# A change to a kernel

A Trainium2 kernel in Tile. Each change is traced through the code before it is run; then its result is given, and at the end why.

## The inputs

From the reference program:

~~~python
D_MODEL = 1024
BATCH = 1
SEQ = 512
DEPTH = 1
N_HEADS = 8
HEAD_DIM = 64
V_DIM = 2 * HEAD_DIM
QK_WIDTH = N_HEADS * 2 * HEAD_DIM
ATTN_WIDTH = N_HEADS * V_DIM
LRU_WIDTH = D_MODEL
LRU_BLOCKS = 8
LRU_BLOCK = LRU_WIDTH // LRU_BLOCKS
CONV_WIDTH = 4
LRU_C = 8.0
D_FF = 4 * D_MODEL
N_BUCKETS = 32
MAX_DISTANCE = 128
Q_BLOCK = 128
EPS = 1e-6
IN_WIDTH = 3 * QK_WIDTH // 2 * 0 + QK_WIDTH + QK_WIDTH + ATTN_WIDTH + 2 * LRU_WIDTH + 2 * D_MODEL
kernel_name = 'hybrid_diffattn_rglru_gated_block'
_drawn_inputs = setup_inputs
def setup_inputs(seed: int = 0) -> dict:
    key = jax.random.key(seed)
    ks = jax.random.split(key, 24)
    f32 = jnp.float32
    nrm = lambda k, shape, scale: jax.random.normal(k, shape, f32) * scale
    gain = lambda k, shape: 1.0 + 0.05 * jax.random.normal(k, shape, f32)
    x = jax.random.normal(ks[0], (BATCH, SEQ, D_MODEL), f32)
    u = jax.random.uniform(ks[15], (DEPTH, LRU_WIDTH), f32, minval=0.9, maxval=0.999)
    a0 = u ** (1.0 / LRU_C)
    lru_lambda = jnp.log(a0) - jnp.log1p(-a0)
    return {
        'x': x,
        'norm_mix_g': gain(ks[1], (DEPTH, D_MODEL)),
        'w_in': nrm(ks[2], (DEPTH, D_MODEL, IN_WIDTH), D_MODEL ** -0.5),
        'q_norm_g': gain(ks[3], (DEPTH, HEAD_DIM)),
        'k_norm_g': gain(ks[4], (DEPTH, HEAD_DIM)),
        'lambda_q1': nrm(ks[5], (DEPTH, HEAD_DIM), 0.1),
        'lambda_k1': nrm(ks[6], (DEPTH, HEAD_DIM), 0.1),
        'lambda_q2': nrm(ks[7], (DEPTH, HEAD_DIM), 0.1),
        'lambda_k2': nrm(ks[8], (DEPTH, HEAD_DIM), 0.1),
        'subln_g': gain(ks[9], (DEPTH, V_DIM)),
        'conv_w': nrm(ks[10], (DEPTH, CONV_WIDTH, LRU_WIDTH), CONV_WIDTH ** -0.5),
        'conv_b': nrm(ks[11], (DEPTH, LRU_WIDTH), 0.02),
        'w_rg_a': nrm(ks[12], (DEPTH, LRU_BLOCKS, LRU_BLOCK, LRU_BLOCK), LRU_BLOCK ** -0.5),
        'b_rg_a': nrm(ks[13], (DEPTH, LRU_BLOCKS, LRU_BLOCK), 0.02),
        'w_rg_x': nrm(ks[14], (DEPTH, LRU_BLOCKS, LRU_BLOCK, LRU_BLOCK), LRU_BLOCK ** -0.5),
        'b_rg_x': nrm(ks[16], (DEPTH, LRU_BLOCKS, LRU_BLOCK), 0.02),
        'lru_lambda': lru_lambda,
        'w_proj_attn': nrm(ks[17], (DEPTH, ATTN_WIDTH, D_MODEL), ATTN_WIDTH ** -0.5),
        'w_proj_rnn': nrm(ks[18], (DEPTH, LRU_WIDTH, D_MODEL), LRU_WIDTH ** -0.5),
        'w_out': nrm(ks[19], (DEPTH, D_MODEL, D_MODEL), D_MODEL ** -0.5),
        'norm_mlp_g': gain(ks[20], (DEPTH, D_MODEL)),
        'w_up': nrm(ks[21], (DEPTH, D_MODEL, D_FF), D_MODEL ** -0.5),
        'w_down': nrm(ks[22], (DEPTH, D_FF, D_MODEL), D_FF ** -0.5),
        'rel_bias': nrm(ks[23], (N_BUCKETS, N_HEADS), 0.5),
    }
def setup_inputs(seed=0):
    import zlib
    import numpy as np
    out = dict(_drawn_inputs(seed))
    spreads = {}
    factors = {'k_norm_g': 2.701, 'lambda_q1': 64.0, 'lambda_k2': 3.396, 'b_rg_a': 64.0, 'b_rg_x': 39.255}
    for name, (base, spread) in spreads.items():
        noise = np.random.default_rng([zlib.crc32(name.encode()), seed]).standard_normal(out[name].shape)
        drawn = base * np.exp(spread * noise) if base else spread * noise
        out[name] = __import__('jax').numpy.asarray(drawn.astype(out[name].dtype))
    for name, factor in factors.items():
        out[name] = (out[name] * factor).astype(out[name].dtype)
    return out
~~~

## The kernel

This version passes the check below. Parts that the changes do not touch are left out, as marked.

~~~python
import math
from contextlib import ExitStack
import numpy as np
import concourse.bass as bass
import concourse.tile as tile
from concourse import mybir
from concourse.masks import make_identity
from concourse._compat import with_exitstack
F32 = mybir.dt.float32
F32R = mybir.dt.float32r
I32 = mybir.dt.int32
AF = mybir.ActivationFunctionType
ALU = mybir.AluOpType
AX = mybir.AxisListType
ORDER = mybir.DependencyInfo(mybir.DependencyClass.NoSync, mybir.DependencyReason.DATA)
P = 128
S = 512
DM = 1024
NT = S // P
KT = DM // P
NH = 8
DFF = 4096
EPS = 1e-6
LAMBDA_INIT = 0.8 - 0.6 * math.exp(0.0)
NBUCKET = 32
TW = 640
MASKED = -1e30
C_CW, C_CB, C_BA, C_BX, C_LM, C_QG, C_KG, C_SG, C_G1, C_G2 = 0, 32, 40, 48, 56, 64, 65, 66, 67, 75
NSM = 83
@with_exitstack
def tile_block(ctx: ExitStack, tc: tile.TileContext, x, w_in, w_rga, w_rgx, w_pa, w_pr, w_o,
               w_up, w_dn, rel_bias, smalls, lamv, onehot, out):
    nc = tc.nc
    cp = ctx.enter_context(tc.tile_pool(name="cp", bufs=1))
    dp = ctx.enter_context(tc.tile_pool(name="dp", bufs=1, space=bass.MemoryType.DRAM))
    wp = ctx.enter_context(tc.tile_pool(name="wp", bufs=3))
    hp = ctx.enter_context(tc.tile_pool(name="hp", bufs=1))
    sm = ctx.enter_context(tc.tile_pool(name="sm", bufs=4))
    es_ps = ExitStack()
    def psum_pool(name):
        es_ps.close()
        return es_ps.enter_context(tc.tile_pool(name=name, bufs=1, space=bass.MemoryType.PSUM, reuse_waits="tile"))
# ... lines 43 to 45 left out
    class InOrder:
        def __init__(self, engine):
            self.engine = engine
        def __getattr__(self, op):
            f = getattr(self.engine, op)
            def go(*a, **k):
                ins = f(*a, **k)
                i = ins.ins if hasattr(ins, "ins") else ins
                if self.engine in last:
                    tc.add_manual_dep(i, last[self.engine], ORDER, reason="order")
                last[self.engine] = i.name
                return ins
            return go
    V, A, G, T = InOrder(nc.vector), InOrder(nc.scalar), InOrder(nc.gpsimd), nc.tensor
    def psum(tag):
        return pp.tile([P, 512], F32, tag=tag, name=tag, bufs=nb[tag])
    slots = [4]
    class Weights:
        def __init__(self, ahead, raws):
            self.reqs, self.raw, self.units = [], [], []
            self.pos, self.done, self.ahead, self.raws = 0, 0, ahead, raws
        def cols(self, w, c0, k0=0, n=KT):
            for k0 in range(k0, k0 + n, 4):
                self.reqs.append((w[k0 * P:(k0 + 4) * P, c0:c0 + 256], 4))
            return self
        def fetch(self):
            while len(self.raw) < min(len(self.reqs), len(self.units) + self.raws):
                src, a = self.reqs[len(self.raw)]
                raw = wp.tile([P, a, 1024 // a], F32, tag="wraw", name="wraw", bufs=2)
                nc.sync.dma_start(raw, src.rearrange("(k p) c -> p k c", p=P))
                self.raw.append(raw)
        def cast(self, pool=None):
            assert pool or slots[0] > 0
            slots[0] -= 0 if pool else 1
            self.fetch()
            n = len(self.units)
            raw, a = self.raw[n], self.reqs[n][1]
            hi, lo = ((pool or wp).tile([P, a, 1024 // a], F32R, tag=t, name=t, bufs=2 if pool else 4) for t in ("whi", "wlo"))
            A.copy(hi, raw)
            V.tensor_tensor(out=lo, in0=raw, in1=hi.bitcast(F32), op=ALU.subtract)
            self.raw[n] = None
            self.units.append((hi, lo))
            self.fetch()
        def pump(self):
            if slots[0] > 0 and len(self.units) < min(len(self.reqs), self.pos + self.ahead):
                self.cast()
        def get(self):
            if len(self.units) == self.pos:
                self.cast()
            self.pos += 1
            return self.units[self.pos - 1]
        def free(self):
            slots[0] += 1
    def mm3(o, l, r, first, last):
        T.matmul(o, l[0], r[0], start=first, stop=False)
        T.matmul(o, l[0], r[1], start=False, stop=False)
        T.matmul(o, l[1], r[0], start=False, stop=last)
    def split(hi, lo, src, scale=None):
        if scale is None:
            A.copy(hi, src)
            V.tensor_tensor(out=lo, in0=src, in1=hi.bitcast(F32), op=ALU.subtract)
        else:
            A.activation(hi, src, AF.Copy, scale=scale)
            V.scalar_tensor_tensor(out=lo, in0=src, scalar=scale, in1=hi.bitcast(F32), op0=ALU.mult, op1=ALU.subtract)
    def cols_proj(ws, acts, done, by_col=False, nu=2):
        kn = 4 * nu
        going.append(1)
        if by_col:
            us, ps = [ws.get() for _ in range(nu)], []
            for c in range(2):
                cs = slice(c * P, (c + 1) * P)
                ps.append(psum("acc"))
                for k in range(kn):
                    hi, lo = us[k // 4]
                    mm3(ps[c], (hi[:, k % 4, cs], lo[:, k % 4, cs]), acts(k), k == 0, k == kn - 1)
                    if k % 4 == 3:
                        if c == 1:
                            ws.free()
                        else:
                            ws.pump()
                        if c + k == kn:
                            done(ps)
                            going.pop()
                        yield 2.6
            return
        ps = [psum("acc"), psum("acc")]
        for u in range(nu):
            hi, lo = ws.get()
            for k in range(4):
                kk = 4 * u + k
                r = acts(kk)
                for c in range(2):
                    cs = slice(c * P, (c + 1) * P)
                    mm3(ps[c], (hi[:, k, cs], lo[:, k, cs]), r, kk == 0, kk == kn - 1)
                if k == 3:
                    ws.free()
                if kk == kn - 1:
                    done(ps)
                    going.pop()
                ws.pump()
                yield 1.3
    def run(g):
        for _ in g:
            pass
    owed, going = [0.0], []
    def fill_in(filler, amount):
        owed[0] += amount
        while owed[0] > 0:
            got = next(filler, None)
            if got is None:
                owed[0] = 0.0
                break
            owed[0] -= got
    def chain(*gs):
        for g in gs:
            yield from g
    ident = cp.tile([P, P], F32, name="ident")
    make_identity(nc, ident)
    ones = cp.tile([P, 1], F32, name="ones")
    G.memset(ones, 1.0)
    warm = cp.tile([P, 1], F32, name="warm")
    A.activation(warm, ones, AF.Tanh)
    mhalf = cp.tile([P, 16], F32, name="mhalf")
    G.memset(mhalf, -0.5)
    def rstd_of(dst, ss, n, width):
        t = sm.tile([P, width], F32, tag="ms", name="ms")
        V.tensor_scalar(out=t, in0=ss, scalar1=1.0 / n, scalar2=EPS, op0=ALU.mult, op1=ALU.add)
        G.tensor_tensor(out=dst, in0=t, in1=mhalf[:, :width], op=ALU.pow)
    hT = [hp.tile([P, KT, S], F32R, tag=f"hT{j}", name=f"hT{j}") for j in range(2)]
    smt = cp.tile([P, NSM], F32, name="smt")
    def h_act(k):
        return hT[0][:, k, :], hT[1][:, k, :]
    def h_tok(k, t):
        ts = slice(t * P, (t + 1) * P)
        return hT[0][:, k, ts], hT[1][:, k, ts]
    def tok_proj(bank, ws, t):
        b = bank[:, 256 * (t % 2):256 * (t % 2) + 256]
        for k in range(KT):
            w = ws[k // 4]
            mm3(b, h_tok(k, t), (w[0][:, k % 4, :], w[1][:, k % 4, :]), k == 0, k == KT - 1)
            if t == NT - 1 and k % 4 == 3:
                wa.free()
        wa.pump()
    OQ, OK_, OV, OX, OG, OGA, OGR = (j * DM for j in range(7))
# ... lines 190 to 209 left out
    actp = es_act.enter_context(tc.tile_pool(name="actp", bufs=16, side="right", reuse_waits="tile"))
    def unit(name, dt=F32R):
        return actp.tile([P, 2, S], dt, tag="unit", name=name)
    def gate_out(dst, j, ps, rb=None):
        u = unit("gate", F32)
        for c in range(2):
            src = ps[c]
            if rb is not None:
                src = u[:, c, :]
                V.tensor_tensor(out=src, in0=ps[c], in1=rb, op=ALU.mult)
            A.activation(u[:, c, :], src, AF.Tanh, scale=0.5)
            dst[2 * j + c] = u[:, c, :]
    with tc.tile_pool(name="p1", bufs=1) as p1:
        on = p1.tile([P, P], F32, name="on")
        G.memset(on, 1.0)
        zero = p1.tile([P, 256], F32R, name="zero")
# ... lines 226 to 229 left out
        ssq = p1.tile([P, S], F32, name="ssq")
        xT = p1.tile([P, KT, S], F32, name="xT")
        hu = [p1.tile([P, KT, S], F32R, name=f"hu{z}", tag=f"hu{z}") for z in range(2)]
        raws = [[(wp if u else p1).tile([P, 4, 256], F32, name="wraw", tag="wraw", bufs=2) for u in range(2)] for z in range(2)]
# ... lines 234 to 242 left out
        ws = [[[wp.tile([P, 4, 256], F32R, tag=t, name=t, bufs=4) for t in ("whi", "wlo")] for u in range(2)] for z in range(2)]
        ps = [[psum("at"), psum("at")] for z in range(2)]
        for k0, k1 in pieces:
            u, kk = k0 // 4, slice(k0 % 4, (k1 - 1) % 4 + 1)
            for k in range(k0, k1):
                split(hu[0][:, k, :], hu[1][:, k, :], xT[:, k, :], smt[:, C_G1 + k:C_G1 + k + 1])
                if k == k0:
                    for z in range(2):
                        split(ws[z][u][0][:, kk, :], ws[z][u][1][:, kk, :], raws[z][u][:, kk, :])
            for k in range(k0, k1):
                sq = ssq if k == 0 else p1.tile([P, S], F32, tag="sq", name="sq", bufs=2)
# ... lines 254 to 256 left out
        def two(k):
            for z in range(2):
                for c in range(2):
                    w = ws[z][k // 4]
                    cs = slice(c * P, (c + 1) * P)
                    mm3(ps[z][c], (w[0][:, k % 4, cs], w[1][:, k % 4, cs]), (hu[0][:, k, :], hu[1][:, k, :]), k == 0, k == KT - 1)
        for k in range(5):
            two(k)
        slots[0] = 2
        wa.cast()
        pr = psum("at")
        for t in range(NT):
            T.matmul(pr[:, t:t + 1], ssq[:, t * P:(t + 1) * P], ones, start=True, stop=True)
        rs = sm.tile([P, NT], F32, tag="rs4", name="rs4")
        rstd_of(rs, pr[:, :NT], DM, NT)
        dg = p1.tile([P, S], F32, name="dg", tag="sq", bufs=2)
        for t in range(NT):
            A.activation(dg[:, t * P:(t + 1) * P], ident, AF.Copy, scale=rs[:, t:t + 1])
        two(5)
        wa.cast()
        rb = p1.tile([P, S], F32, name="rb")
        gu = cols_proj(wa, lambda k: (hu[0][:, k, :], hu[1][:, k, :]), lambda ps: gate_out(tga, 2, ps, rb))
        pb = psum("acc")
        T.matmul(pb, on, dg, start=True, stop=True)
# ... lines 281 to 284 left out
        for k in range(KT + 1):
            if k < KT:
                (G if k % 3 == 1 else V).tensor_tensor(out=xT[:, k, :], in0=xT[:, k, :], in1=rb, op=ALU.mult)
            if k > 0:
                split(hT[0][:, k - 1, :], hT[1][:, k - 1, :], xT[:, k - 1, :], smt[:, C_G1 + k - 1:C_G1 + k])
                next(gu)
        wa.pump()
        for z in range(2):
            gate_out(tga, z, ps[z], rb)
    qg = cp.tile([P, 1], F32, name="qg")
    V.tensor_scalar(out=qg, in0=smt[:, C_QG:C_QG + 1], scalar1=0.125, scalar2=None, op0=ALU.mult)
    kg = smt[:, C_KG:C_KG + 1]
    sg = cp.tile([P, 1], F32, name="sg")
    V.tensor_scalar(out=sg, in0=smt[:, C_SG:C_SG + 1], scalar1=1.0 - LAMBDA_INIT, scalar2=None, op0=ALU.mult)
    hb = cp.tile([P, 16], F32, name="hb")
    V.tensor_scalar(out=hb, in0=smt[:, C_BA:C_BA + 16], scalar1=0.5, scalar2=None, op0=ALU.mult)
    lneg = cp.tile([P, 1], F32, name="lneg")
    sp = cp.tile([P, 2, KT], F32, name="sp")
    tdram = dp.tile([NH, TW], F32, name="tdram")
    trep = [dp.tile([1, P * TW], F32, name=f"trep{h}", tag=f"trep{h}") for h in range(NH)]
    rdram = dp.tile([NH, S], F32, name="rdram")
    es_at = ExitStack()
    wk = es_at.enter_context(tc.tile_pool(name="wk", bufs=1, reuse_waits="tile"))
    toep = [wk.tile([P, S], F32, tag=f"toep{h}", name=f"toep{h}") for h in range(NH)]
    PT = []
    for half in range(2):
        PT.append([wk.tile([P, 2 + 2 * half, 256], F32R, name=f"pt{half}{z}", tag=f"pt{half}{z}") for z in range(2)])
        for z in range(2):
            G.memset(PT[half][z][:, 1 + 2 * half, 0:P].bitcast(F32), 0.0)
    def work(name):
        return wk.tile([P, S], F32, tag="pe", name=name, bufs=5)
    def bias_table():
        parts = ((0, 512), (512, 128))
        ohs = []
        for c0, n in parts:
            o = work("oh")
            nc.sync.dma_start(o[:64, :n], onehot[:, c0:c0 + n])
            ohs.append(o)
        rb = sm.tile([64, 32], F32, name="rbt", tag="rbt", bufs=1)
        G.memset(rb, 0.0)
# ... lines 325 to 340 left out
    def lam_diff(lt):
        lv = lt[:, :256].rearrange("p (a b c) -> p a b c", a=2, b=2)
        pv = lt[:, 256:384].rearrange("p (a c) -> p a c", a=2)
        V.tensor_tensor(out=pv, in0=lv[:, :, 0, :], in1=lv[:, :, 1, :], op=ALU.mult)
        t2 = lambda n: sm.tile([P, 2], F32, name=n, tag=n, bufs=1)
        ls, le = t2("ls"), t2("le")
        V.tensor_reduce(out=ls, in_=pv, axis=AX.X, op=ALU.add)
        A.activation(le, ls, AF.Exp)
        V.scalar_tensor_tensor(out=lneg, in0=le[:, 1:2], scalar=-LAMBDA_INIT, in1=le[:, 0:1], op0=ALU.add, op1=ALU.subtract)
    def softplus():
        lam = smt[:, C_LM:C_LM + KT]
        t8 = lambda n: sm.tile([P, KT], F32, name=n, tag=n, bufs=1)
        ab, e, den, s, s2, po, tmp, mx = (t8(n) for n in ("ab", "e", "den", "s", "s2", "po", "tmp", "mxl"))
        V.tensor_scalar(out=mx, in0=lam, scalar1=-1.0, scalar2=0.0, op0=ALU.mult, op1=ALU.max)
        V.memset(po, 1.0 / 17.0)
        A.activation(ab, lam, AF.Abs)
        A.activation(e, ab, AF.Exp, scale=-1.0)
        yield
        V.tensor_scalar(out=den, in0=e, scalar1=2.0, scalar2=None, op0=ALU.add)
# ... lines 360 to 362 left out
        V.tensor_tensor(out=s, in0=e, in1=tmp, op=ALU.mult)
        yield
        V.tensor_tensor(out=s2, in0=s, in1=s, op=ALU.mult)
        yield
        for j in range(7, -1, -1):
            V.tensor_tensor(out=tmp, in0=po, in1=s2, op=ALU.mult)
            yield
            V.tensor_scalar(out=po, in0=tmp, scalar1=1.0 / (2 * j + 1), scalar2=None, op0=ALU.add)
            yield
        V.tensor_tensor(out=tmp, in0=po, in1=s, op=ALU.mult)
        yield
        V.scalar_tensor_tensor(out=den, in0=tmp, scalar=2.0, in1=mx, op0=ALU.mult, op1=ALU.add)
        yield
        V.tensor_scalar(out=sp[:, 0, :], in0=den, scalar1=-4.0, scalar2=None, op0=ALU.mult)
        V.tensor_scalar(out=sp[:, 1, :], in0=den, scalar1=2.0, scalar2=None, op0=ALU.mult)
        yield
    def qkv_pair(j, qk, v):
        def proj(o, bank):
            ws = [wa.get(), wa.get()]
            for t in range(NT):
                if t % 2 == 0:
                    bank.append(psum("acc"))
                tok_proj(bank[t // 2], ws, t)
                yield 2.6
        def normed_a(b, qn):
            n = wk.tile([P, S], F32, tag="qn", name="qn", bufs=4)
            A.activation(n, b, AF.Square)
            ss = sm.tile([P, 8], F32, tag="ss8", name="ss8")
            V.tensor_reduce(out=ss, in_=n.rearrange("p (g d) -> p g d", g=8), axis=AX.X, op=ALU.add)
            rs = sm.tile([P, 8], F32, tag="rs8", name="rs8")
            rstd_of(rs, ss, 64, 8)
            qn.append(n)
            return b, n, rs
        def normed_b(b, n, rs):
            V.tensor_tensor(out=n.rearrange("p (g d) -> p g d", g=8), in0=b.rearrange("p (g d) -> p g d", g=8),
                            in1=rs.rearrange("p (g o) -> p g o", o=1).broadcast_to([P, 8, 64]), op=ALU.mult)
        def turn(qi, qn, gsc, hh):
            ps = psum("at")
            for t in range(NT):
                c0 = 256 * (t % 2) + P * hh
                T.transpose(out=ps[:, t * P:(t + 1) * P], in_=qn[t // 2][:, c0:c0 + P], identity=ident)
            d = unit("qkT")
            split(d[:, 0, :], d[:, 1, :], ps, gsc)
            qk[hh, qi] = d
        banks = {o: [] for o in (OQ, OK_, OV)}
        qn = {o: [] for o in (OQ, OK_)}
        pend, half = [], []
        for o, qi, gsc in ((OQ, 0, qg), (OK_, 1, kg), (OV, None, None)):
            for t, cost in enumerate(proj(o, banks[o])):
                half.append(None)
                ready = half.pop(0) if len(half) > 2 else None
                if ready:
                    normed_b(*ready)
                if t % 2 == 1:
                    b = banks[o][t // 2]
                    if o != OV:
                        half[-1] = normed_a(b, qn[o])
                    else:
                        vt = wk.tile([P, 2, 2, 256], F32R, tag="v", name="v", bufs=4)
                        split(vt[:, 0], vt[:, 1], b.rearrange("p (t c) -> p t c", t=2))
                        v.append(vt)
                if pend and t >= 2:
                    turn(*pend.pop(0))
                    cost += 0.45
                yield cost
                if j == 0 and o == OV and t == 0:
                    lam_diff(lt)
                if j == 0 and o != OQ:
                    next(bt)
            if o != OV:
                pend = [(qi, qn[o], gsc, 0), (qi, qn[o], gsc, 1)]
    def attention(fills, qks, vs, pads):
        st = {}
        def place(s):
            return s // NT, s % NT
        def logits(s):
            h, i = place(s)
            qk = qks[h // 2]
            qT, kT = qk[h % 2, 0], qk[h % 2, 1]
            N = max(256, P * (i + 1))
            lg = [psum("at"), psum("at")]
            for a, (x0, y0) in enumerate(((0, 0), (0, 1), (1, 0))):
                for c in range(2):
                    r = slice(64 * c, 64 * c + 64)
                    T.matmul(lg[c][:, :N], qT[r, x0, i * P:(i + 1) * P], kT[r, y0, :N], start=a == 0, stop=a == 2)
            st[s] = lg
        def soft_a(s):
# ... lines 450 to 452 left out
            mx = sm.tile([P, 2], F32, tag="mx", name="mx")
# ... lines 454 to 457 left out
            nm = sm.tile([P, 2], F32, tag="nm", name="nm")
            V.tensor_scalar(out=nm, in0=mx, scalar1=-1.0, scalar2=None, op0=ALU.mult)
            sums = sm.tile([P, 2], F32, tag="sums", name="sums")
            for c in range(2):
                A.activation(pe[c][:, :n], pe[c][:, :n], AF.Exp, bias=nm[:, c:c + 1], accum_out=sums[:, c:c + 1])
            st[s] = pe, sums
        def soft_b(s):
            n = P * (s % NT + 1)
            pe, sums = st[s]
            rc = sm.tile([P, 2], F32, tag="rc", name="rc")
            V.reciprocal(rc, sums)
            r2 = sm.tile([P, 1], F32, tag="r2", name="r2")
            V.tensor_scalar(out=r2, in0=rc[:, 1:2], scalar1=lneg, scalar2=None, op0=ALU.mult)
            V.tensor_scalar(out=pe[0][:, :n], in0=pe[0][:, :n], scalar1=rc[:, 0:1], scalar2=None, op0=ALU.mult)
            V.scalar_tensor_tensor(out=pe[0][:, :n], in0=pe[1][:, :n], scalar=r2, in1=pe[0][:, :n], op0=ALU.mult, op1=ALU.add)
            st[s] = pe[0]
        def turn(s):
            i = s % NT
            tp = psum("at")
            for b in range(i + 1):
                T.transpose(out=tp[:, b * P:(b + 1) * P], in_=st[s][:, b * P:(b + 1) * P], identity=ident)
            tv = tp[:, :P * (i + 1)].rearrange("p (b q) -> p b q", b=i + 1)
            half, qs = i // 2, slice((i % 2) * P, (i % 2) * P + P)
            pt = PT[half]
            split(pt[0][:, :i + 1, qs], pt[1][:, :i + 1, qs], tv)
        def av(s):
            h, i = place(s)
            half = i // 2
            pt = PT[half]
            if half == 0:
                st["av", h] = psum("at")
            o = st["av", h]
            for k in range(i + 1):
                vt = vs[h // 2][k // 2]
                hh = h % 2
                mm3(o[:, 256 * half:256 * half + 256], (vt[:, 0, k % 2, P * hh:P * hh + P], vt[:, 1, k % 2, P * hh:P * hh + P]),
                    (pt[0][:, k, :], pt[1][:, k, :]), k == 0, k == i)
        def post_a(h):
            o = st["av", h]
            of = wk.tile([P, S], F32, tag="of", name="of", bufs=2)
            sq = wk.tile([P, S], F32, tag="osq", name="osq")
            A.copy(of, o)
            A.activation(sq, o, AF.Square)
            st["of", h] = of, sq
        def post_b(h):
            of, sq = st["of", h]
            ps = psum("at")
            for t in range(NT):
                T.matmul(ps[:, t:t + 1], sq[:, t * P:(t + 1) * P], ones, start=True, stop=True)
            rs = sm.tile([P, NT], F32, tag="rs4", name="rs4")
            rstd_of(rs, ps[:, :NT], P, NT)
            G.dma_start(rdram[h, :].rearrange("(t p) -> p t", p=P), rs)
        def post_c(h):
            rb_ = wk.tile([P, S], F32, tag="osq", name="rb")
            G.dma_start(rb_, rdram[h:h + 1, :].broadcast_to([P, S]))
            st["rb", h] = rb_
        def post_d(h):
            of = st["of", h][0]
            V.tensor_tensor(out=of, in0=of, in1=st["rb", h], op=ALU.mult)
            aT[h] = unit("aT")
            split(aT[h][:, 0, :], aT[h][:, 1, :], of, sg)
        acts = {}
        def at(step, f, *a):
            acts.setdefault(step, []).append((f, a))
        for s in range(NH * NT):
            h, i = place(s)
# ... lines 524 to 535 left out
        for step in sorted(acts):
# ... lines 537 to 539 left out
            if step == 30:
                wa.ahead = wa.raws = 1
            if step == 36:
                wb.fetch()
            if step % (2 * NT) == 0 and j < NH // 2:
                run(fills[j])
                owed[0] = 0.0
            for f, a in sorted(acts[step], key=lambda z: order.index(z[0])):
                f(*a)
            next(bt, None)
            next(spg, None)
            fill_in(fills[min(j + 1, NH // 2)], pads[min(j, NH // 2)])
    def rnn_chunk(j, rp):
        def w2(name, dt=F32, bufs=2):
            return rp.tile([P, S], dt, tag=name, name=name, bufs=bufs)
        graw = rp.tile([P, 2, 2, P], F32, tag="graw", name="graw")
        for z, wsrc in enumerate((w_rga, w_rgx)):
            nc.sync.dma_start(graw[:, z], wsrc[2 * j:2 * j + 2].rearrange("n e f -> e n f"))
        gw = [rp.tile([P, 2, 2, P], F32R, tag=f"gw{z}", name=f"gw{z}") for z in range(2)]
        c1 = math.sqrt(2.0 / math.pi)
        d = [dict() for _ in range(2)]
        both = range(2)
        cw = lambda tap, c: smt[:, C_CW + 8 * tap + 2 * j + c:C_CW + 8 * tap + 2 * j + c + 1]
        def conv(px):
            def head():
                split(gw[0], gw[1], graw)
                for c in both:
                    t = 2 * j + c
                    d[c]["xc"] = w2("xc")
                    A.activation(d[c]["xc"], px[c], AF.Identity, scale=cw(3, c), bias=smt[:, C_CB + t:C_CB + t + 1])
            def tap(n):
                sh = 3 - n
                for c in both:
                    xc = d[c]["xc"]
                    V.scalar_tensor_tensor(out=xc[:, sh:], in0=px[c][:, :S - sh], scalar=cw(n, c), in1=xc[:, sh:], op0=ALU.mult, op1=ALU.add)
            def tail():
                for c in both:
                    d[c]["x2"] = w2("xh", F32R), w2("xl", F32R)
                    split(*d[c]["x2"], d[c]["xc"])
            return [head] + [lambda n=n: tap(n) for n in range(3)] + [tail]
        def gelu(pg):
            def a():
                for c in both:
                    d[c]["q"] = w2("q")
                    A.activation(d[c]["q"], pg[c], AF.Square)
                for c in both:
                    V.tensor_scalar(out=d[c]["q"], in0=d[c]["q"], scalar1=0.044715 * c1, scalar2=c1, op0=ALU.mult, op1=ALU.add)
            def b():
                for c in both:
                    V.tensor_tensor(out=d[c]["q"], in0=pg[c], in1=d[c]["q"], op=ALU.mult)
                for c in both:
                    A.activation(d[c]["q"], d[c]["q"], AF.Tanh)
            def e():
                for c in both:
                    V.scalar_tensor_tensor(out=d[c]["q"], in0=d[c]["q"], scalar=1.0, in1=pg[c], op0=ALU.add, op1=ALU.mult)
            return [a, b, e]
        def gates():
            for c in both:
                t = 2 * j + c
                th = []
                for z in range(2):
# ... lines 601 to 603 left out
                    A.activation(tt, ps, AF.Tanh, scale=0.5, bias=hb[:, 8 * z + t:8 * z + t + 1])
                    th.append(tt)
                d[c]["th"] = th
                ae = d[c]["ae"] = w2("ae")
                A.activation(ae, th[0], AF.Exp, scale=sp[:, 0, t:t + 1], bias=sp[:, 0, t:t + 1])
                A.activation(th[0], th[0], AF.Tanh, scale=sp[:, 1, t:t + 1], bias=sp[:, 1, t:t + 1])
        def lru():
            def a():
                for c in both:
                    w, ae = d[c]["th"][0], d[c]["ae"]
                    V.scalar_tensor_tensor(out=w, in0=ae, scalar=1.0, in1=w, op0=ALU.add, op1=ALU.mult)
            def b():
                for c in both:
                    w, ae = d[c]["th"][0], d[c]["ae"]
                    V.scalar_tensor_tensor(out=ae, in0=w, scalar=2.0, in1=w, op0=ALU.subtract, op1=ALU.mult)
                for c in both:
                    A.activation(d[c]["ae"], d[c]["ae"], AF.Sqrt, scale=-0.25)
            def e():
                for c in both:
                    V.scalar_tensor_tensor(out=d[c]["th"][1], in0=d[c]["th"][1], scalar=1.0, in1=d[c]["xc"], op0=ALU.add, op1=ALU.mult)
            def f():
                for c in both:
                    w = d[c]["th"][0]
                    A.activation(w, w, AF.Identity, scale=-1.0, bias=ones)
            def g():
                for c in both:
                    V.tensor_tensor(out=d[c]["th"][1], in0=d[c]["th"][1], in1=d[c]["ae"], op=ALU.mult)
            def h():
                for c in both:
                    V.tensor_tensor_scan(out=d[c]["ae"], data0=d[c]["th"][0], data1=d[c]["th"][1], initial=0.0, op0=ALU.mult, op1=ALU.add)
            def i():
                for c in both:
                    V.scalar_tensor_tensor(out=d[c]["q"], in0=d[c]["q"], scalar=0.5, in1=d[c]["ae"], op0=ALU.mult, op1=ALU.mult)
            def k():
                for c in both:
                    t = 2 * j + c
                    R[t] = rp.tile([P, 2, S], F32R, tag="R", name="R", bufs=8)
                    split(R[t][:, 0, :], R[t][:, 1, :], d[c]["q"])
            return [e, a, b, f, g, h, i, k]
        return conv, gelu, gates, lru
    def gate(dst, js):
        for j in js:
            yield from cols_proj(wa, h_act, lambda ps: gate_out(dst, j, ps), nb["at"] == 5)
    def y_attn():
        for j in range(4):
            def done(ps, j=j):
                for c in range(2):
                    d = tga[2 * j + c]
                    V.scalar_tensor_tensor(out=d, in0=d, scalar=1.0, in1=ps[c], op0=ALU.add, op1=ALU.mult)
            yield from cols_proj(wa, lambda k: (aT[k][:, 0, :], aT[k][:, 1, :]), done)
    def y_rnn(mh):
        for j in range(4):
            def done(ps, j=j):
                for c in range(2):
                    t = 2 * j + c
                    m = tgr[t]
                    V.scalar_tensor_tensor(out=m, in0=m, scalar=1.0, in1=ps[c], op0=ALU.add, op1=ALU.mult)
                    V.tensor_tensor(out=m, in0=m, in1=tga[t], op=ALU.add)
                    mT[t] = mh[0][:, t, :], mh[1][:, t, :]
                    split(mT[t][0], mT[t][1], m, 0.5)
            yield from cols_proj(wb, lambda k: (R[k][:, 0, :], R[k][:, 1, :]), done)
    ga = chain(gate(tga, [3]), gate(tgr, range(4)))
    bt = bias_table()
    next(bt)
    lt = work("lt")
    nc.sync.dma_start(lt[:, :256].rearrange("p (a b c) -> p a b c", a=2, b=2),
# ... lines 670 to 672 left out
    attention([qkv_pair(j, qks[j], vs[j]) for j in range(4)] + [ga], qks, vs, [3.6] * 4 + [2.8])
    while going:
        next(ga)
    wb.pump()
    es_at.close()
    pp = psum_pool("ppb")
    nb = {"acc": 6, "at": 2}
    with tc.tile_pool(name="rp", bufs=1, reuse_waits="tile") as rp:
# ... lines 681 to 683 left out
        def tick(cost):
            fill_in(fill, cost * 0.35)
            spare[0] += 1
            while side and spare[0] > 0:
                spare[0] -= 1
                side.pop(0)()
            spare[0] = min(spare[0], 1)
        keep = []
        pend = None
        for j in range(4):
            conv, gelu, gates, lru = rnn_chunk(j, rp)
            for n, cost in enumerate(cols_proj(wb, h_act, keep.append)):
                if pend and n == 2:
                    pend[0]()
                    side.extend(pend[1]())
                    pend = None
                tick(cost)
            side[:0] = conv(keep.pop())
            for cost in cols_proj(wb, h_act, keep.append):
                tick(cost)
            side.extend(gelu(keep.pop()))
            pend = gates, lru
        tick(2.6)
        pend[0]()
        side.extend(pend[1]())
        wa.ahead = 2
        while side:
            tick(4.0)
        run(fill)
        wb.ahead, wb.raws = 3, 2
        mh = [hp.tile([P, KT, S], F32R, tag=f"hT{j}", name=f"mT{j}") for j in range(2)]
        run(y_rnn(mh))
    es_act.close()
    pp = psum_pool("ppc")
    nb = {"acc": 8}
    fin = ctx.enter_context(tc.tile_pool(name="fin", bufs=1, reuse_waits="tile"))
    x2 = fin.tile([P, KT, S], F32, name="x2")
    for k in range(0, KT, 2):
        nc.sync.dma_start(x2[:, k:k + 2, :], x[k * P:(k + 2) * P, :].rearrange("(k p) s -> p k s", p=P))
    onesr = fin.tile([P, P], F32R, name="onesr")
    r2 = fin.tile([P, S], F32, name="r2")
    scratch = fin.tile([P, 6, S], F32, tag="us", name="scratch", bufs=2)
    G.memset(scratch[:, 0, :P], 1.0)
    V.tensor_copy(onesr, scratch[:, 0, :P])
    ssq = scratch[:, 1, :]
    def form_tile(name):
        return fin.tile([P, 4, 256], F32, tag="fa", name=name, bufs=2)
    def split_raw(fa, dst):
        split(dst[:, 0, 0:3], dst[:, 1, 0:3], fa[:, 0:3])
    def sums(fa):
        fs = fin.tile([P, 4, 256], F32, tag="fs", name="fs")
        G.tensor_tensor(out=fs[:, 0], in0=fa[:, 3], in1=fa[:, 2], op=ALU.subtract)
        G.tensor_tensor(out=fs[:, 1], in0=fs[:, 0], in1=fa[:, 0], op=ALU.subtract)
        G.tensor_tensor(out=fs[:, 2], in0=fa[:, 0], in1=fa[:, 3], op=ALU.subtract)
        G.tensor_tensor(out=fs[:, 3], in0=fa[:, 1], in1=fs[:, 1], op=ALU.add)
        return fs
    def split_sums(fs, dst):
        split(dst[:, 0, 3:7], dst[:, 1, 3:7], fs)
    h2s = [fin.tile([P, 2, 7, 256], F32R, tag=f"h2s{j}", name=f"h2s{j}") for j in range(4)]
    owing = []
    def merged(j):
        def done(ps):
            fa = form_tile("h2f")
            for c in range(2):
                t = 2 * j + c
                V.tensor_tensor(out=x2[:, t, :], in0=ps[c], in1=x2[:, t, :], op=ALU.add)
                dst = fa[:, 0:4:3, :] if c == 0 else fa[:, 1:3, :]
                A.activation(dst, x2[:, t, :].rearrange("p (h s) -> p h s", h=2), AF.Copy, scale=smt[:, C_G2 + t:C_G2 + t + 1])
            split_raw(fa, h2s[j])
            fs = sums(fa)
            owing.append(lambda: split_sums(fs, h2s[j]))
            for c in range(2):
                t = 2 * j + c
                sq = ssq if t == 0 else scratch[:, 2 + t % 2, :]
                A.activation(sq, x2[:, t, :], AF.Square)
                if t:
                    G.tensor_tensor(out=ssq, in0=ssq, in1=sq, op=ALU.add)
        return cols_proj(wb, lambda k: mT[k], done)
    PRODUCTS = {"M1": 0, "M2": 1, "M4": 2, "M5": 3, "M6": 4, "M7": 5, "M3": 6}
    TAIL = ("M6", "M5", "M7", "M3", "M4")
    units, steps = [], []
    for ch in range(4):
        for kind in ("up", "down"):
            u0 = len(units)
            for m in range(4):
                units.append((kind, ch, m))
            full, most, rest = range(4), range(3), range(3, 4)
            rows = []
            if kind == "down" or ch == 0:
                rows += [(u0, p, most) for p in ("M1", "M2", "M5")] + [(u0 + 1, p, most) for p in ("M1", "M2")]
                rows += [(u0, p, rest) for p in ("M1", "M2")] + [(u0 + 1, p, rest) for p in ("M1", "M2")]
                rows += [(u0, p, rest if p == "M5" else full) for p in TAIL] + [(u0 + 1, p, full) for p in TAIL]
            else:
                rows += [(u, p, full) for u in (u0, u0 + 1) for p in ("M1", "M2") + TAIL]
            rows += [(u, p, full) for u in (u0 + 2, u0 + 3) for p in ("M1", "M2") + TAIL]
            steps += rows
    ops = list(dict.fromkeys((u, p) for u, p, _ in steps))
    raw, tsum, cast_of, finished, banks, acts = {}, {}, {}, set(), {}, {}
    n_cast, n_load, n_add = [0], [0], [0]
    OPS = 8
    def blocks(v):
        kind, ch, m = units[v]
        w = w_up[:, 1024 * ch + 256 * m:1024 * ch + 256 * m + 256] if kind == "up" else w_dn[1024 * ch:1024 * ch + 1024, 256 * m:256 * m + 256]
        w = w.rearrange("(k two p) (h c) -> two h p k c", two=2, p=P, h=2)
        return w[0, 0], w[0, 1], w[1, 0], w[1, 1]
    def load(v):
        b11, _, b21, b22 = blocks(v)
        t = [fin.tile([P, 4, P], F32, tag="rb", name=n, bufs=6) for n in ("b11", "b21", "b22")]
        ts = wp.tile([P, 2, 4, P], F32, tag="wraw", name="t13", bufs=2)
        nc.sync.dma_start(ts[:, 0], b11)
        nc.sync.dma_start(ts[:, 1], b22)
        for d, s in zip(t, (b11, b21, b22)):
            nc.sync.dma_start(d, s)
        raw[v] = t + [ts]
    def add(v):
        b12 = blocks(v)[1]
        for z in range(2):
            G.dma_start(raw[v][3][:, z], b12, accum_op=ALU.add)
    def cast(n):
        v, p = ops[n]
        b11, b21, b22, ts = raw[v]
        if p == "M6":
            t = tsum[v] = fin.tile([P, 2, 4, P], F32, tag="t24", name="t24")
            V.tensor_tensor(out=t[:, 0], in0=ts[:, 0], in1=b22, op=ALU.add)
            V.tensor_tensor(out=t[:, 1], in0=t[:, 0], in1=b21, op=ALU.add)
        src = {"M1": b11, "M2": b21, "M3": b22, "M5": ts[:, 0], "M7": ts[:, 1]}.get(p)
        if src is None:
            src = tsum[v][:, 0 if p == "M6" else 1]
        o = wp.tile([P, 2, 4, P], F32R, tag=("whi", "wlo")[n % 2], name="op", bufs=4)
        split(o[:, 0], o[:, 1], src)
        cast_of[v, p] = o
    def pump(limit, most=2):
        while n_load[0] < len(units) and (len(wb.units) + 1 - len(wb.reqs) >= n_load[0] or len(wb.units) == len(wb.reqs)) and (
                n_load[0] < 2 or all((n_load[0] - 2, p) in cast_of for p in PRODUCTS)):
            load(n_load[0])
            n_load[0] += 1
        for _ in range(most):
            n = n_cast[0]
            if n >= len(ops) or n >= limit or (n >= OPS and ops[n - OPS] not in finished):
                return
            v, p = ops[n]
            while n_add[0] <= v or (n_add[0] == v + 1 < n_load[0] and p == "M5") or (n_add[0] < 2 == n_load[0]):
                add(n_add[0])
                n_add[0] += 1
            cast(n)
            n_cast[0] += 1
    clk, due = [0.0], []
    def later(us, f):
        due.append((clk[0] + us, f))
    def tick(us):
        clk[0] += us
        for d in sorted(due, key=lambda d: d[0]):
            if d[0] <= clk[0]:
                due.remove(d)
                d[1]()
    def up_out(v, p, X, Y, Z):
        ch, m = units[v][1:]
        if p == "M1":
            acts[v] = form_tile("uf")
        fa = acts[v]
        if p == "M1":
            A.copy(fa[:, 0], Y)
        elif p == "M2":
            V.tensor_tensor(out=fa[:, 0], in0=X, in1=fa[:, 0], op=ALU.add)
        elif p == "M6":
            A.copy(fa[:, 1], Y)
        elif p == "M5":
            A.copy(fa[:, 2], Z)
        elif p == "M7":
            V.tensor_tensor(out=fa[:, 2], in0=fa[:, 2], in1=Y, op=ALU.subtract)
        elif p == "M3":
            V.tensor_tensor(out=fa[:, 1], in0=Z, in1=fa[:, 1], op=ALU.subtract)
            A.activation(fa[:, 0:3], fa[:, 0:3], AF.Relu)
            G.tensor_tensor(out=fa[:, 0:3], in0=fa[:, 0:3], in1=fa[:, 0:3], op=ALU.mult)
        elif p == "M4":
            A.activation(fa[:, 3], Y, AF.Relu)
            G.tensor_tensor(out=fa[:, 3], in0=fa[:, 3], in1=fa[:, 3], op=ALU.mult)
            u = hp.tile([P, 2, 7, 256], F32R, tag=f"hT{m}", name=f"us{m}") if m < 2 else fin.tile([P, 2, 7, 256], F32R, tag="us", name=f"us{m}", bufs=2)
            us[m] = u
            fs = sums(fa)
            later(2.0 if m == 3 else 4.0, lambda: split_raw(fa, u))
            later(4.3 if m == 3 else 8.0, lambda: split_sums(fs, u))
    us = [None] * 4
    def down_out(v, p, X, Y, Z):
        ch, m = units[v][1:]
        for q, ps, c, h, op in (("M1", Y, 0, 0, ALU.add), ("M2", X, 0, 0, ALU.add), ("M6", Y, 1, 0, None), ("M5", Z, 1, 1, ALU.add),
                                ("M7", Y, 1, 1, None), ("M3", Z, 1, 0, ALU.add), ("M4", Y, 0, 1, ALU.add)):
            if q == p:
                o = x2[:, 2 * m + c, 256 * h:256 * h + 256]
                if op is None:
                    V.tensor_tensor(out=o, in0=o, in1=ps, op=ALU.subtract)
                else:
                    V.tensor_tensor(out=o, in0=ps, in1=o, op=op)
        if ch == 3:
            for q, c, h in (("M2", 0, 0), ("M7", 1, 1), ("M3", 1, 0), ("M4", 0, 1)):
                if q == p:
                    s = slice(256 * h, 256 * h + 256)
                    o = x2[:, 2 * m + c, s]
                    V.tensor_tensor(out=o, in0=o, in1=r2[:, s], op=ALU.mult)
                    nc.sync.dma_start(out[(2 * m + c) * P:(2 * m + c + 1) * P, s], o)
    def norm2():
        s2 = [fin.tile([P, 4, 256], F32R, tag="fa", name="s2", bufs=2) for _ in range(1)][0]
        hi, lo = s2[:, 0:2].rearrange("p a b -> p (a b)"), s2[:, 2:4].rearrange("p a b -> p (a b)")
        split(hi, lo, ssq)
        ps = psum("acc")
        T.matmul(ps, onesr, hi, start=True, stop=False)
        T.matmul(ps, onesr, lo, start=False, stop=True)
        m = scratch[:, 4, :]
        V.tensor_scalar(out=m, in0=ps, scalar1=1.0 / DM, scalar2=EPS, op0=ALU.mult, op1=ALU.add)
        later(2.0, lambda: V.reciprocal(r2, m))
        for t in range(KT):
            later(4.0 + 1.5 * t, lambda t=t: V.tensor_tensor(out=x2[:, t, :], in0=x2[:, t, :], in1=m, op=ALU.mult))
    for j in range(4):
        for n, _ in enumerate(merged(j)):
            if n == 0 and owing:
                owing.pop(0)()
            pump(2 * slots[0] if len(wb.units) == len(wb.reqs) else 0)
    pump(8, 3)
    owing.pop(0)()
    seen = {}
    for s, (v, p, pairs) in enumerate(steps):
        kind, ch, m = units[v]
        if v not in banks:
            banks[v] = [psum("acc")[:, :256] for _ in range(3)]
        X, Y, Z = banks[v]
        b = {"M2": X, "M5": Z, "M3": Z}.get(p, Y)
        src = h2s if kind == "up" else us
        while (v, p) not in cast_of:
            pump(len(ops), 1)
        o = cast_of[v, p]
        f = PRODUCTS[p]
        for i in pairs:
            a = src[i]
            k = seen[v, p] = seen.get((v, p), 0) + 1
            first = k == 1 and p in ("M1", "M2", "M5")
            for n, (l, r) in enumerate(((0, 0), (0, 1), (1, 0))):
                T.matmul(b, o[:, l, i], a[:, r, f], start=first and n == 0, stop=k == 4 and n == 2, skip_group_check=True)
        tick(0.36 * len(pairs))
        if seen[v, p] == 4:
            finished.add((v, p))
            (up_out if kind == "up" else down_out)(v, p, X, Y, Z)
        if s == 16:
            norm2()
        pump(len(ops))
    es_ps.close()
def _onehot():
    d = 511 - np.arange(TW)
    n = np.maximum(d, 0)
    nf = np.maximum(n, 1).astype(np.float32)
    large = 16 + (np.log(nf / np.float32(16)) / np.float32(math.log(8.0)) * np.float32(16)).astype(np.int32)
    b = np.where(n < 16, n, np.minimum(large, NBUCKET - 1))
    oh = np.zeros((64, TW), np.float32)
    for y in range(TW):
        oh[b[y] if d[y] >= 0 else NBUCKET, y] = 1.0
    return oh
def kernel(**inputs):
    import concourse.bacc as _bacc
    from concourse.bass_utils import run_bass_kernel_spmd as _run
    g = {k: np.asarray(v) for k, v in inputs.items()}
    pt = lambda a: a.reshape(-1, KT, P).transpose(2, 0, 1).reshape(P, -1)
    smalls = np.concatenate([
        pt(g["conv_w"][0]), pt(g["conv_b"]), pt(g["b_rg_a"].reshape(1, DM)), pt(g["b_rg_x"].reshape(1, DM)), pt(g["lru_lambda"]),
        np.tile(g["q_norm_g"][0], 2).reshape(P, 1), np.tile(g["k_norm_g"][0], 2).reshape(P, 1), g["subln_g"][0].reshape(P, 1), pt(g["norm_mix_g"]), pt(g["norm_mlp_g"])], axis=1)
# ... lines 947 to 952 left out
    for name, a in ins.items():
        a = np.ascontiguousarray(a)
        arrays[f"in_{name}_dram"] = a
        args.append(nc.dram_tensor(f"in_{name}_dram", a.shape, mybir.dt.from_np(a.dtype), kind="ExternalInput").ap())
    args.append(nc.dram_tensor("out_0_dram", (DM, S), F32, kind="ExternalOutput").ap())
# ... lines 958 to 962 left out
~~~

## The check

Each version is built for the chip and then run in the instruction-level simulator with its race detector on. The run must end, and the outputs must be finite and agree with the reference within bounds. A version can fail by a data race, a semaphore race, a deadlock, NaN or inf, wrong values, a read of memory that it has not written, or a refusal by the build. The simulator fills memory that was never written with NaN and refuses most reads of bytes that still belong to an earlier tile. Tile gives a tile its slot at its first write; tiles of one tag take their slots in the order in which the code first writes them, while other ready work may be reordered; a deadlock over slots is found when the kernel is built. The race detector takes semaphore waits and drains, with what follows from them, as order. Queue order serves between TensorE's matmuls and transposes, except in the row-tile case below; on another engine it does not order a compute instruction's write after an earlier compute instruction's read, whatever the distance. It also counts as data races, when nothing orders them, two engines on one PSUM bank and 32-partition quadrant, reads included; two matmuls from different row tiles of one tiling mode into one bank and quadrant; and two Pool instructions in which different Q7 cores both read or both write the same 16 partitions, the cores being counted from each operand's start partition. A wait on an engine's compute instruction covers its earlier compute instructions. Most reads of SBUF or PSUM bytes last written under another tensor's name are refused, padding included.

## Change 1, to the kernel above

~~~diff
--- before.py
+++ after.py
@@ -730,12 +730,12 @@
         return fin.tile([P, 4, 256], F32, tag="fa", name=name, bufs=2)
     def split_raw(fa, dst):
         split(dst[:, 0, 0:3], dst[:, 1, 0:3], fa[:, 0:3])
-    def sums(fa):
+    def sums(fa, E):
         fs = fin.tile([P, 4, 256], F32, tag="fs", name="fs")
-        G.tensor_tensor(out=fs[:, 0], in0=fa[:, 3], in1=fa[:, 2], op=ALU.subtract)
-        G.tensor_tensor(out=fs[:, 1], in0=fs[:, 0], in1=fa[:, 0], op=ALU.subtract)
-        G.tensor_tensor(out=fs[:, 2], in0=fa[:, 0], in1=fa[:, 3], op=ALU.subtract)
-        G.tensor_tensor(out=fs[:, 3], in0=fa[:, 1], in1=fs[:, 1], op=ALU.add)
+        E.tensor_tensor(out=fs[:, 0], in0=fa[:, 3], in1=fa[:, 2], op=ALU.subtract)
+        E.tensor_tensor(out=fs[:, 1], in0=fs[:, 0], in1=fa[:, 0], op=ALU.subtract)
+        E.tensor_tensor(out=fs[:, 2], in0=fa[:, 0], in1=fa[:, 3], op=ALU.subtract)
+        E.tensor_tensor(out=fs[:, 3], in0=fa[:, 1], in1=fs[:, 1], op=ALU.add)
         return fs
     def split_sums(fs, dst):
         split(dst[:, 0, 3:7], dst[:, 1, 3:7], fs)
@@ -750,7 +750,7 @@
                 dst = fa[:, 0:4:3, :] if c == 0 else fa[:, 1:3, :]
                 A.activation(dst, x2[:, t, :].rearrange("p (h s) -> p h s", h=2), AF.Copy, scale=smt[:, C_G2 + t:C_G2 + t + 1])
             split_raw(fa, h2s[j])
-            fs = sums(fa)
+            fs = sums(fa, V if j == 3 else G)
             owing.append(lambda: split_sums(fs, h2s[j]))
             for c in range(2):
                 t = 2 * j + c
@@ -799,19 +799,24 @@
         b12 = blocks(v)[1]
         for z in range(2):
             G.dma_start(raw[v][3][:, z], b12, accum_op=ALU.add)
-    def cast(n):
+    half = []
+    def cast_lo():
+        while half:
+            key, o, src = half.pop(0)
+            V.tensor_tensor(out=o[:, 1], in0=src, in1=o[:, 0].bitcast(F32), op=ALU.subtract)
+            cast_of[key] = o
+    def cast_hi(n):
         v, p = ops[n]
         b11, b21, b22, ts = raw[v]
-        if p == "M6":
+        if p == "M1":
             t = tsum[v] = fin.tile([P, 2, 4, P], F32, tag="t24", name="t24")
             V.tensor_tensor(out=t[:, 0], in0=ts[:, 0], in1=b22, op=ALU.add)
             V.tensor_tensor(out=t[:, 1], in0=t[:, 0], in1=b21, op=ALU.add)
-        src = {"M1": b11, "M2": b21, "M3": b22, "M5": ts[:, 0], "M7": ts[:, 1]}.get(p)
-        if src is None:
-            src = tsum[v][:, 0 if p == "M6" else 1]
+        t = tsum[v]
+        src = {"M1": b11, "M2": b21, "M3": b22, "M5": ts[:, 0], "M7": ts[:, 1], "M6": t[:, 0], "M4": t[:, 1]}[p]
         o = wp.tile([P, 2, 4, P], F32R, tag=("whi", "wlo")[n % 2], name="op", bufs=4)
-        split(o[:, 0], o[:, 1], src)
-        cast_of[v, p] = o
+        A.copy(o[:, 0], src)
+        half.append(((v, p), o, src))
     def pump(limit, most=2):
         while n_load[0] < len(units) and (len(wb.units) + 1 - len(wb.reqs) >= n_load[0] or len(wb.units) == len(wb.reqs)) and (
                 n_load[0] < 2 or all((n_load[0] - 2, p) in cast_of for p in PRODUCTS)):
@@ -819,13 +824,14 @@
             n_load[0] += 1
         for _ in range(most):
             n = n_cast[0]
+            cast_lo()
             if n >= len(ops) or n >= limit or (n >= OPS and ops[n - OPS] not in finished):
                 return
             v, p = ops[n]
             while n_add[0] <= v or (n_add[0] == v + 1 < n_load[0] and p == "M5") or (n_add[0] < 2 == n_load[0]):
                 add(n_add[0])
                 n_add[0] += 1
-            cast(n)
+            cast_hi(n)
             n_cast[0] += 1
     clk, due = [0.0], []
     def later(us, f):
@@ -841,6 +847,7 @@
         if p == "M1":
             acts[v] = form_tile("uf")
         fa = acts[v]
+        E = V if m == 3 else G
         if p == "M1":
             A.copy(fa[:, 0], Y)
         elif p == "M2":
@@ -853,16 +860,22 @@
             V.tensor_tensor(out=fa[:, 2], in0=fa[:, 2], in1=Y, op=ALU.subtract)
         elif p == "M3":
             V.tensor_tensor(out=fa[:, 1], in0=Z, in1=fa[:, 1], op=ALU.subtract)
-            A.activation(fa[:, 0:3], fa[:, 0:3], AF.Relu)
-            G.tensor_tensor(out=fa[:, 0:3], in0=fa[:, 0:3], in1=fa[:, 0:3], op=ALU.mult)
+            later(0.5, lambda: relu2(fa[:, 0:3], fa[:, 0:3], E))
         elif p == "M4":
-            A.activation(fa[:, 3], Y, AF.Relu)
-            G.tensor_tensor(out=fa[:, 3], in0=fa[:, 3], in1=fa[:, 3], op=ALU.mult)
+            relu2(fa[:, 3], Y, E)
             u = hp.tile([P, 2, 7, 256], F32R, tag=f"hT{m}", name=f"us{m}") if m < 2 else fin.tile([P, 2, 7, 256], F32R, tag="us", name=f"us{m}", bufs=2)
             us[m] = u
-            fs = sums(fa)
-            later(2.0 if m == 3 else 4.0, lambda: split_raw(fa, u))
-            later(4.3 if m == 3 else 8.0, lambda: split_sums(fs, u))
+            got = []
+            later(0.5, lambda: got.append(sums(fa, E)))
+            split_later((1.0, 1.5) if m == 3 else (3.0, 4.5), lambda: fa[:, 0:3], u, 0)
+            split_later((2.0, 3.0) if m == 3 else (8.0, 9.5), lambda: got[0], u, 3)
+    def relu2(dst, src, E):
+        A.activation(dst, src, AF.Relu)
+        E.tensor_tensor(out=dst, in0=dst, in1=dst, op=ALU.mult)
+    def split_later(when, src, dst, f0):
+        f = slice(f0, 3 if f0 == 0 else 7)
+        later(when[0], lambda: A.copy(dst[:, 0, f], src()))
+        later(when[1], lambda: V.tensor_tensor(out=dst[:, 1, f], in0=src(), in1=dst[:, 0, f].bitcast(F32), op=ALU.subtract))
     us = [None] * 4
     def down_out(v, p, X, Y, Z):
         ch, m = units[v][1:]
~~~

### Trace

1. The diff, hunk by hunk.
 - `sums(fa, E)`: the four writes of `fs` (tag "fs", pool `fin`, one slot) go to engine `E` instead of `G`.
 - `merged`: passes `V` for j == 3, else `G`.
 - `cast` becomes `cast_hi` (A copy, list `half`) and `cast_lo` (V subtract, then `cast_of`). The tile "t24" is now made and written at "M1", before at "M6".
 - `pump`: calls `cast_lo()` in each trip, ahead of the return test, and `cast_hi(n)` in place of `cast(n)`.
 - `up_out`: `E` chosen by m; the M3 square and the M4 sums and splits are put on the `later` list, through `relu2` and `split_later`. Tiles: "fa", "fs", "us", "hT0", "hT1".

2. `sums` on `V`: the operands are `fa` and `fs`, both F32 in SBUF, 128 partitions starting at partition 0. A Vector subtract or add takes these. Both SBUF inputs start in the same quadrant, so the hang rule of the Trainium skill's VectorE page is not touched. Callers: `merged` and `up_out`, both pass two arguments. Closed.

3. Is every cast operand finished before a matmul reads it? `cast_hi` appends to `half`; `cast_of[key] = o` is set only in `cast_lo`. The consumer runs `while (v, p) not in cast_of: pump(len(ops), 1)`. In `pump`, `cast_lo()` stands before the `return`, so a pending half is finished even when `n >= len(ops)` or the OPS window is full. For the last op, n_cast == len(ops), the next `pump` empties `half` and returns. No endless Python loop comes from this, and no matmul is written ahead of the V subtract. Closed by the position of `cast_lo()`.

4. Does the window on "whi"/"wlo" still hold? Tags alternate by n % 2 with bufs=4, and `ops[n - OPS] not in finished` still stands. The window is unchanged, and the half pending is at most one op deep since each trip empties it first. Closed.

5. The load test `all((n_load[0] - 2, p) in cast_of ...)` is now met one trip later, as the last op enters `cast_of` late. It only delays loads; `raw[v]` for v is needed at `add(v)`. Within 14 ops of two units, the last op of unit v-2 is cast before the first of v in the plain order. In the interleaved order of unit pair (u0, u0+1) the first op of u0+1 follows three ops of u0, so its predecessor u0-1 is already complete, and `load` needs only that. Closed.

6. The tile "t24". It is made by `t = tsum[v] = fin.tile([P, 2, 4, P], F32, tag="t24", name="t24")` with no bufs, and `fin` has bufs=1: one slot. Writers: two V additions, now at (v, "M1"). Readers: the casts of (v, "M6") and (v, "M4"), each an `A.copy(o[:, 0], src)` and a V subtract with `in0=src`. So the tile's life runs from op (v, M1) to op (v, M4).
 Question: does any other unit's M1 fall inside that life?

7. The order of ops is `list(dict.fromkeys((u, p) for u, p, _ in steps))`. The first step group is kind "up", ch 0, so the first branch applies with u0 = 0. Rows: (0,M1), (0,M2), (0,M5), (1,M1), (1,M2) with `most`; then M1 and M2 of both with `rest`, which are repeats; then TAIL of 0: M6, M5 (repeat), M7, M3, M4; then TAIL of 1.
 Ops by number: 0 = (0,M1), 1 = (0,M2), 2 = (0,M5), 3 = (1,M1), 4 = (1,M2), 5 = (0,M6), 6 = (0,M7), 7 = (0,M3), 8 = (0,M4), 9 = (1,M6).
 Thus op 3 writes the t24 of unit 1 while ops 5 and 8 still have to read the t24 of unit 0.

8. The old code for comparison: unit 0's t24 was written at op 5 and last read at op 8; unit 1's was first written at op 9. The lives did not overlap, so one slot sufficed. The change stretches them to 0..8 and 3 onwards.

9. What happens at op 3 on the machine? The first write is `V.tensor_tensor(out=t[:, 0], in0=ts[:, 0], in1=b22, op=ALU.add)` for unit 1. It needs the only "t24" slot, held by unit 0's tile until all its accessors are done. Among them is the V subtract of `cast_lo` for (0,M6), with `in0=src` being `tsum[0][:, 0]`. That subtract is written later on `V`. `InOrder` records `tc.add_manual_dep(i, last[self.engine], ORDER, ...)` from each V instruction to the one before it, so the subtract may not be scheduled ahead of unit 1's addition.
 The cycle: addition(unit 1) waits for the slot; the slot waits for subtract(0,M6) and subtract(0,M4); these wait, through the V chain, for addition(unit 1).

10. Could reordering, or an early release, open the cycle? Other engines may run on, and `A.copy` for (0,M6) could go ahead, but the V reads are accessors of the same tile and lie behind the blocked write on the same chain. The Python side does reach ops 5 and 8, as `pump` waits for no device event, so the late accessors are really recorded. Nothing closes it.

11. Might a read of stale bytes come first instead? Unit 0's reads name unit 0's tile, which keeps the slot; unit 1 is simply never given it. The stall precedes any wrong read, and the build finds slot deadlocks.

12. The `later` hunks, briefly. M3's `relu2` is due after 0.5; the next full row ticks 0.36 * 4 = 1.44, ahead of M4's `up_out`, so `fa[:, 0:3]` is squared before `sums`. `got[0]` is filled at 0.5 and first read at 2.0 or 8.0. For m = 2 the last split, at 9.5, fires within the seven rows of m = 3 (10.08), before the "down" unit reads `us[2]`. For m = 3 it is done by 3.0, and five `most` rows take 5.4. The single "fs" slot: unit 0's last read of it, at 9.5, is written after unit 1's sums, due 7.2 + 0.5. That V subtract waits on no instruction of those G sums through the printed chains, unless a V instruction between them needs a later G one; this is a lesser doubt beside step 9.

13. Weighing: the t24 cycle is certain on every schedule, since it follows from one slot, the op order and the V chain, and it recurs at each "down" group. It is met when the kernel is built, before any data is computed. The "fs" doubt is only possible. The forecast is a deadlock over the "t24" slot.

Verdict before the run: it deadlocks (chance of passing: 3 in 100).

### Result

The version deadlocked.

~~~text
DeadlockException: Deadlock detected!
Tile t13_5593 (needed by I-5594, InstDMACopy from kernel.py::793) is waiting for a slot of tag 'wraw' of pool 'wp' (bufs=2); all of that tag's slots are held by t13_5302, t13_5359.
Tile b22_5592 (needed by I-5598, InstDMACopy from kernel.py::796) is waiting for a slot of tag 'rb' of pool 'fin' (bufs=6); all of that tag's slots are held by b11_5356, b11_5590, b21_5357, b21_5591, b22_5301, b22_5358.
Tile t24_5439 (needed by I-5440, InstTensorTensor from kernel.py::52) is waiting for a slot of tag 't24' (without tag= or offset=, a tile's tag is its name) of pool 'fin' (bufs=1); all of that tag's slots are held by t24_5387.
If the tiles on a line above must be live at the same time, raise bufs= for their tag or give some of them another tag.
  line 971, in kernel: with tile.TileContext(nc) as tc:
~~~

## Trying a fix

Steps 7 and 9 found it: t24_5439, unit 1's, needs at I-5440 the slot held by t24_5387, unit 0's. Unit 1's sums must wait for M6. Likewise, fa of unit 0 is last read at 4.5, but `norm2` reuses fa at 4.32; that read must precede.

~~~diff
--- before.py
+++ after.py
@@ -809,10 +809,11 @@
         v, p = ops[n]
         b11, b21, b22, ts = raw[v]
-        if p == "M1":
+        if v not in tsum and (p == "M6" or (p == "M1" and (v == 0 or (v - 1, "M4") in cast_of))):
             t = tsum[v] = fin.tile([P, 2, 4, P], F32, tag="t24", name="t24")
             V.tensor_tensor(out=t[:, 0], in0=ts[:, 0], in1=b22, op=ALU.add)
             V.tensor_tensor(out=t[:, 1], in0=t[:, 0], in1=b21, op=ALU.add)
-        t = tsum[v]
-        src = {"M1": b11, "M2": b21, "M3": b22, "M5": ts[:, 0], "M7": ts[:, 1], "M6": t[:, 0], "M4": t[:, 1]}[p]
+        src = {"M1": b11, "M2": b21, "M3": b22, "M5": ts[:, 0], "M7": ts[:, 1]}.get(p)
+        if src is None:
+            src = tsum[v][:, 0 if p == "M6" else 1]
         o = wp.tile([P, 2, 4, P], F32R, tag=("whi", "wlo")[n % 2], name="op", bufs=4)
         A.copy(o[:, 0], src)
@@ -868,6 +869,6 @@
             got = []
             later(0.5, lambda: got.append(sums(fa, E)))
-            split_later((1.0, 1.5) if m == 3 else (3.0, 4.5), lambda: fa[:, 0:3], u, 0)
-            split_later((2.0, 3.0) if m == 3 else (8.0, 9.5), lambda: got[0], u, 3)
+            split_later((1.0, 1.5) if m == 3 else (2.5, 4.0), lambda: fa[:, 0:3], u, 0)
+            split_later((2.0, 3.0) if m == 3 else (5.5, 7.0), lambda: got[0], u, 3)
     def relu2(dst, src, E):
         A.activation(dst, src, AF.Relu)
~~~

The sums stay at M1 wherever the previous unit's M4 cast is complete; only the second interleaved unit defers to M6, so one t24 slot suffices and SBUF use is unchanged. Reads of fa end at 4.0, before `norm2`; reads of fs end at 7.0, before the next sums at 7.7. The main risk is another slot wait through the V, A or G chains, reached only now; the printed orders show none. Chance of passing: 85 in 100.

The patched version passed the check.

The run confirms that the t24 writes and shortened `later` times pass together; it was not run on a chip. The patch cures the fault. It gives up the early t24 sums for the second unit of each of the five interleaved groups, and some delay of the splits for m below 3. No hunk ran alone, so neither the "fa" cycle nor the need for 5.5 and 7.0 is proven.

## Why change 1 failed

The rule comes from the message and the code: a slot passes on only when the old tile's accessors are done, and `InOrder` keeps V in the order written. So every reader on V of the old tile must be written before the new tile's first write there. Before the change, `if p == "M6":` did this: unit 1's sums came at op 9, after op 8's cast.

The likely second cycle runs through two engines. Units 0 and 1 hold both "fa" slots when `norm2` first writes `s2`, of the same tag, by a copy on A. The subtract of `norm2` on V reads that copy, and the subtract of unit 0's `fa` due at 4.5 stands behind it in the V chain, while the copy waits for the slot. Before the change the split of `fa`, due at 4.0, was written by the tick at 4.32, ahead of `norm2`.

On a chip. The build stops while the instructions are being ordered, so no program exists and nothing reaches a chip.

The trace in hindsight. Steps 6 to 10 decided it, and they hold. Step 12's "fs" doubt is not settled by the runs, since the patched version moves those reads to 5.5 and 7.0, ahead of the next sums due at 7.7. The trace missed the likely "fa" cycle at `norm2`, which follows from 4.5 against 3 * 1.44 = 4.32; the patched version does not have it, with that read at 4.0. No deciding step rested on left-out lines.

To carry over. When a change writes a tile earlier or defers a tile's last read, list the interleaved operations and check that no access that the slot must wait for stands, by engine order or by data, behind the first write of the tile that needs the slot. The two need not be on the same engine.
